# Transformer block with sparse attention, memory cross-attention and squared-ReLU feed-forward layers

A Trainium2 kernel in Tile, and a series of changes to it. Each change is traced through the code, then its result is given.

The kernel runs one transformer block over 1024 rows: projections, sparse attention (`nsa` and `dsa`), cross-attention to a memory, and a squared-ReLU feed-forward part. Many matmuls split their operands into a rounded `F32R` part and a remainder and add three products in one PSUM bank. The work is written as Python generators: `attend` makes the attention outputs and stores them in `oT_dr`, while `fill` projects the second half of the rows and then runs `four_tiles` and `mlp` on the first four row tiles. Weights, activations and small intermediates come from rings of tagged tiles, and the keys and values of the memory pass through the DRAM tiles `KX` and `VX`. Tile places the semaphores from the reads and writes it traces, and a tile waits for a slot of its tag until the readers of an earlier tile are done.

## The inputs

The reference program's inputs, by name, type and shape:

~~~text
x: float32 [1, 1024, 1024]
mem: float32 [1, 256, 1024]
norm1_g: float32 [1, 1024]
w_in: float32 [1, 1024, 1760]
dsa_cq_g: float32 [1, 256]
dsa_ckv_g: float32 [1, 128]
w_dsa_uq: float32 [1, 256, 512]
w_dsa_ukv: float32 [1, 128, 128]
w_idx_q: float32 [1, 256, 512]
idx_k_ln_g: float32 [1, 64]
idx_k_ln_b: float32 [1, 64]
dsa_qn_g: float32 [1, 64]
dsa_kn_g: float32 [1, 64]
nsa_cmp_pe: float32 [1, 2, 32, 64]
w_nsa_cmp: float32 [1, 2, 32, 64, 64]
nsa_qn_g: float32 [1, 64]
nsa_kn_g: float32 [1, 3, 64]
w_out: float32 [1, 1024, 1024]
norm2_g: float32 [1, 1024]
mem_norm_g: float32 [1, 1024]
w_xq: float32 [1, 1024, 512]
w_xk: float32 [1, 1024, 512]
w_xv: float32 [1, 1024, 512]
xq_norm_g: float32 [1, 128]
xk_norm_g: float32 [1, 128]
w_xo: float32 [1, 512, 1024]
norm3_g: float32 [1, 1024]
w_ff_in: float32 [1, 1024, 4096]
w_ff_out: float32 [1, 4096, 1024]
~~~

## The kernel

This version passes the check below. Parts that the changes do not touch are left out, as marked.

~~~python
import math
from contextlib import ExitStack, contextmanager
import numpy as np
import concourse.bass as bass
import concourse.tile as tile
from concourse import mybir
F32 = mybir.dt.float32
F32R = mybir.dt.float32r
BF16 = mybir.dt.bfloat16
U32 = mybir.dt.uint32
I32 = mybir.dt.int32
I16 = mybir.dt.int16
U16 = mybir.dt.uint16
AF = mybir.ActivationFunctionType
ALU = mybir.AluOpType
AX = mybir.AxisListType
PSUM = bass.MemoryType.PSUM
DRAM = bass.MemoryType.DRAM
P = 128
L = 1024
DM = 1024
NT = L // P
PARTS = ((0, 4), (4, 4))
EPS = 1e-6
BIG = 1e30
TOPK = 256
IDX_SCALE = 8 ** -0.5 * 64 ** -0.5
XSCALE = 128 ** -0.5
NCMP = 63
KG = 2
NS = 4
G = 3
RINGS = {
# ... lines 34 to 41 left out
PSUMS = {"p1": {"D": 4, "M": 3, "C": 1}, "main": {"S": 2, "PT": 2, "PV": 1, "D": 2, "M": 1}}
TAGS = {"p1": ("D", "M", "C"), "p2": ("D", "M", "D"), "dn": ("D", "M"), "d2": ("S", "PT"), "d3": ("D", "M")}
PLAN_HEAD = ("ag", "av")
PLAN_MAIN = ("ag",)
PLAN_TAIL = ("ag", "av")
SLC, WIN, DSA, IDX = 0, 2, 4, 5
_INS = ["x", "mem", "norm1_g", "w_in", "dsa_cq_g", "dsa_ckv_g", "w_dsa_uq", "w_dsa_ukv", "w_idx_q", "idx_k_ln_g",
        "idx_k_ln_b", "dsa_qn_g", "dsa_kn_g", "nsa_cmp_pe", "w_nsa_cmp", "nsa_qn_g", "nsa_kn_g", "w_out", "norm2_g",
        "mem_norm_g", "w_xq", "w_xk", "w_xv", "xq_norm_g", "xk_norm_g", "w_xo", "norm3_g", "w_ff_in", "w_ff_out"]
def shape_constants():
# ... lines 52 to 65 left out
    return {
        "c_ident": np.eye(P, dtype=np.float32),
        "c_trig": np.ascontiguousarray(np.concatenate([cos, s2], 1).reshape(NT, P, 96).transpose(1, 0, 2)),
        "c_ctab": np.tile(np.stack([c2[end], s2[end]], 1), (2, 1, 1)),
# ... lines 70 to 72 left out
TC_ARGS = {"schedule_with_timeline_sim": True}
PACES = (1.5, 1.35, 1.35, 1.75, 1.75)
REST = 70.0
def drain(gen):
    for _ in gen:
        pass
# ... lines 79 to 128 left out
def chain(*gens):
    for x in gens:
        yield from x
def alternate(*streams):
    streams = list(streams)
    i = 0
    while streams:
        i %= len(streams)
        w = next(streams[i], None)
        if w is None:
            streams.pop(i)
        else:
            i += 1
            yield w
# ... lines 143 to 150 left out
def build(nc, tc, I, C, out):
    v, s, g, te = nc.vector, nc.scalar, nc.gpsimd, nc.tensor
    ctx = ExitStack()
    W = {n: I[n][0] for n in I}
    cst = ctx.enter_context(tc.tile_pool(name="cst", bufs=1))
    dr = ctx.enter_context(tc.tile_pool(name="dr", bufs=1, space=DRAM))
    psum = {"pool": None, "n": None}
    at_pool = tc.tile_pool(name="at", bufs=1, side="right", reuse_waits="tile")
    at = at_pool.__enter__()
    sp_pool = tc.tile_pool(name="sp", bufs=1, side="right", reuse_waits="tile")
    srow = sp_pool.__enter__()
    pre_pool = tc.tile_pool(name="pre", bufs=1, reuse_waits="tile")
    pre = pre_pool.__enter__()
    p1_pool, p1_psum = tc.tile_pool(name="p1", bufs=1, reuse_waits="tile"), tc.tile_pool(name="ps1", bufs=1, space=PSUM)
    p1 = p1_pool.__enter__()
    psum.update(pool=p1_psum.__enter__(), n=PSUMS["p1"])
    def pst(tag, shape):
        return psum["pool"].tile(shape, F32, tag=tag, name="ps" + tag, bufs=psum["n"][tag],
                                 padded_shape=[P, 512 // int(np.prod(shape[2:]))] + list(shape[2:]))
    def ring(pool, tag, shape, dt=F32):
        n = RINGS[pool.name if isinstance(pool.name, str) else "dn"][tag]
        return pool.tile(shape, dt, tag=tag, name=tag, bufs=n)
    def row(ap):
        return ap[None, :]
    def const(name, shape, pool=cst):
        t = pool.tile(shape, F32, tag=name, name=name)
        nc.sync.dma_start(t, C[name])
        return t
    def const16(name, shape):
        t = at.tile(shape, BF16, tag=name, name=name)
        f = ring(p1, "x4", shape)
        nc.sync.dma_start(f, C[name])
        v.tensor_copy(t, f)
        return t
    def bcast(name, src, w):
        t = cst.tile([P, w], F32, tag=name, name=name)
        nc.sync.dma_start(t, src.to_broadcast([P, w]))
        return t
    def swap(x):
        return halves(x)[..., ::-1, :]
    def halves(x):
        if len(x.shape) == 2:
            return x.rearrange("p (j i) -> p j i", j=2)
        return x.rearrange("p h (j i) -> p h j i", j=2)
    def mm(o, a, b, start, stop):
        te.matmul(o, a, b, start=start, stop=stop)
    def small(pool, tag, w, dt=F32, bufs=2, p=P):
        return pool.tile([p, w], dt, tag=tag, name=tag, bufs=bufs)
    late = {"x": ring(p1, "x4", [P, DM]), "g": p1.tile([P, DM], F32, tag="g", name="g")}
# ... lines 200 to 202 left out
    mhalf = cst.tile([P, 1], F32, tag="mhalf", name="mhalf")
    v.memset(mhalf, -0.5)
    def rsqrt_of(pool, ss, n, w, tag):
        ms = small(pool, tag + "ms", w)
        v.tensor_scalar(ms, ss, 1.0 / n, EPS, op0=ALU.mult, op1=ALU.add)
        r = small(pool, tag + "r", w)
        g.tensor_tensor(r, ms, mhalf[:, 0:1].to_broadcast([P, w]), op=ALU.pow)
        return r
    def split_ps(src, hi, lo):
        late["round"] = s.activation(hi, src, AF.Copy).ins
        late["split"] = v.tensor_tensor(lo, src, hi, op=ALU.subtract).ins
# ... lines 214 to 224 left out
    def load_w(pool, shape, *srcs):
        raw = ring(pool, "wraw", shape)
        for dst, src in srcs:
            nc.sync.dma_start(dst(raw), src)
        hi, lo = ring(pool, "whi", shape, F32R), ring(pool, "wlo", shape, F32R)
        split_w(raw, hi, lo)
        return hi, lo
    made, behind = {}, []
    def keep_behind(n):
        while len(behind) > n:
            for dst, src in behind.pop(0):
                nc.sync.dma_start(dst, src.bitcast(F32))
    def keep_split(key, ws):
        kept = [dr.tile(list(w.shape), F32, tag=f"W{a}{key[0]}_{key[1]}", name=f"W{a}{key[0]}_{key[1]}") for a, w in enumerate(ws)]
        made[key] = kept
        behind.append(list(zip(kept, ws)))
        keep_behind(4)
    ORDER = {4: (0, 1), 0: (2, 0), 1: (1, 2), 5: (0, 1), 6: (2, 0), 2: (1, 2), 3: (1, 2)}
    def load_split(pool, chunk, h):
        where = ORDER[chunk][h]
        got = []
        for k in (2 * h, 2 * h + 1):
            srcs = made[chunk, k]
            if where == 0:
                both = pre.tile([P, 2, KG, 256], F32R, tag="w", name="w", bufs=2)
# ... lines 250 to 257 left out
    def load_whole(pool, shape, *srcs):
        wholes["i"] += 1
        raw = ring(pool, ("whi", "wlo")[wholes["i"] % 2], shape)
        for dst, src in srcs:
            nc.sync.dma_start(dst(raw), src)
        return [raw]
    turns = {"i": 0}
    banks = {}
    def bank(pool, shape):
        turns["i"] += 1
        tags = banks[pool.name]
        return pst(tags[turns["i"] % len(tags)], shape)
    def to_T(pool, x_t, xs, nk, tags=None):
        for c in range(0, nk, 4):
            m = min(4, nk - c)
# ... lines 273 to 281 left out
            else:
                v.tensor_copy(xs[0][:, c:c + m, :], pt)
    def norm_T(pool, x_t, gb, xs, after):
        ss = small(at, "nss", 1)
        xn = ring(pool, "x4", [P, DM])
# ... lines 287 to 289 left out
        for c in range(0, DM, 512):
            cs = slice(c, c + 512)
            v.scalar_tensor_tensor(xn[:, cs], x_t[:, cs], r[:, 0:1], gb[:, cs], op0=ALU.mult, op1=ALU.mult)
            to_T(pool, xn[:, cs], [x[:, c // P:c // P + 4] for x in xs], 4)
    def norm_T2(pool, x_t, gb, xs, tags=None):
        ss = small(pool, "nss", 1)
        s.activation(xs[0], x_t.rearrange("p (k c) -> p k c", c=P), AF.Square, accum_out=ss)
# ... lines 297 to 301 left out
    LAST_FIRST = (4, 5, 6, 7, 0, 1, 2, 3)
    def weights(pool, xs, nk, wsrc, parts, chunk=None, ks=None):
        w = sum(n for _, n in parts)
        if chunk is not None and (chunk, 0) in made:
            for h in range(nk // KG // 2):
                yield from load_split(pool, chunk, h)
            return
        for k0 in (ks or range(nk))[::KG]:
            kn = min(KG, nk - k0)
            srcs, o = [], 0
            for c0, n in parts:
                srcs.append((lambda r, o=o, n=n: r[:, :, o:o + n],
                             wsrc[k0 * P:(k0 + kn) * P, c0:c0 + n].rearrange("(k p) n -> p k n", p=P)))
                o += n
            ws = load_w(pool, [P, kn, w], *srcs) if len(xs) == 2 else load_whole(pool, [P, kn, w], *srcs)
            if chunk is not None:
                keep_split((chunk, k0 // KG), ws)
            for k in range(kn):
                yield [x[:, k, :] for x in ws]
    def gemm(pool, xs, nk, nt, wsrc, chunks, consume, begun=None, keep=None, ks=None):
        for ci, parts in enumerate(chunks):
            w = sum(n for _, n in parts)
            gr = begun[ci] if begun and ci < len(begun) else list(
                weights(pool, xs, nk, wsrc, parts, None if keep is None else keep + ci, ks))
            for t in range(nt):
                pt = pst(TAGS[pool.name][0], [P, w])
                for i, k in enumerate(ks or range(nk)):
                    if len(xs) == 1:
                        mm(pt, xs[0](t, k), gr[i][0], i == 0, i == nk - 1)
                        continue
                    wh, wl = gr[i]
                    xh, xl = xs[0](t, k), xs[1](t, k)
                    mm(pt, xh, wh, i == 0, False)
                    mm(pt, xh, wl, False, False)
                    mm(pt, xl, wh, False, i == nk - 1)
                consume(ci, t, pt)
                yield nk * (5 - len(xs)) * w / 2400.0
    def row_by_row(pool, xs, nk, nt, wsrc, chunks, consume):
        gs = [list(weights(pool, xs, nk, wsrc, parts)) for parts in chunks]
        for t in range(nt):
            for ci, (parts, gr) in enumerate(zip(chunks, gs)):
                yield from gemm(pool, [lambda _, k, x=x, t=t: x(t, k) for x in xs], nk, 1, wsrc, [parts],
                                lambda c, u, pt, ci=ci, t=t: consume(ci, t, pt), [gr])
    def xT(pool, nt, whole=False):
        parts = [pool.tile([P, DM // P, nt * P], F32 if whole else F32R, tag="x" + n, name="x" + n)
                 for n in ("h" if whole else "hl")]
        return (parts, [lambda t, k, x=x: x[:, k, t * P:(t + 1) * P] for x in parts],
                lambda t: [x[:, :, t * P:(t + 1) * P] for x in parts])
    def gain(pool, src, tag="x4"):
        gb = ring(pool, tag, [P, DM])
        nc.sync.dma_start(gb, row(src).to_broadcast([P, DM]))
        return gb
    def gain2(pool, src):
        gs = [ring(pool, "h", [P, 512]) for _ in range(2)]
        for i, gb in enumerate(gs):
            nc.sync.dma_start(gb, row(src[i * 512:(i + 1) * 512]).to_broadcast([P, 512]))
        return gs
    qraw = [[[dr.tile([P, n, 256], F32, tag=f"q{k}{t}{c}", name=f"q{k}{t}{c}") for c in range(2)] for t, n in PARTS]
            for k in range(3)]
    oT_dr = [[dr.tile([P, 4, P], F32, tag=f"o{t}{c}", name=f"o{t}{c}") for c in range(2)] for t in range(NT)]
    KX = [[dr.tile([P, 2, 256], F32R, tag=f"KX{a}{c}", name=f"KX{a}{c}") for c in range(2)] for a in range(2)]
    VX = [[dr.tile([P, 2, 256], F32R, tag=f"VX{a}{c}", name=f"VX{a}{c}") for c in range(2)] for a in range(2)]
    x2_dr = [dr.tile([P, DM], F32, tag=f"x2{t}", name=f"x2{t}") for t in range(NT)]
    ahead = {0: late["x"]}
    def load_x(x_t, t):
        return nc.sync.dma_start(x_t, I["x"][0, t * P:(t + 1) * P, :])
# ... lines 368 to 375 left out
    def constants(pool):
        pc, kg = [pool.tile([P, 512], F32, tag="pc", name="pc", bufs=2) for _ in range(2)]
# ... lines 378 to 388 left out
    def project(pool, part, late, st):
# ... lines 390 to 408 left out
        KT = []
# ... lines 410 to 422 left out
        def consume(ci, t, pt):
            T = t0 + t
# ... lines 425 to 456 left out
            if ci in (5, 6):
                b = ci - 5
                V = st["V"][b]
                s.activation(kraw[t][:, 2 * b:2 * b + 2, :], pt[:, :128].rearrange("p (a d) -> p a d", d=64), AF.Copy)
                split_ps(pt[:, 128:256].rearrange("p (a d) -> p a d", d=64), V[:, T, :, 0, :], V[:, T, :, 1, :])
        def w_in(chunks, first, begun=None):
            return gemm(pool, xf, DM // P, nt, W["w_in"], chunks,
                        lambda ci, t, pt: consume(ci + first, t, pt), begun and [begun], first)
        def consume_kv(ci, t, pt):
            s.activation(kraw[t][:, DSA, :], pt[:, :64], AF.Copy)
            split_ps(pt[:, 64:128], st["Vd"][:, t0 + t, 0, :], st["Vd"][:, t0 + t, 1, :])
        def k_prep():
            for t in range(nt):
                T = t0 + t
# ... lines 471 to 513 left out
        if whole:
            wkv = [[pool.tile([P, P], F32, tag="wkv", name="wkv")]]
# ... lines 516 to 525 left out
        if not whole:
            late["q"] = pre.tile([P, 4, 64], F32, tag="q", name="q")
            nc.sync.dma_start(late["q"], qraw[1][0][0][:, 0, :].rearrange("p (h d) -> p h d", d=64))
            keep_behind(0)
        def up(k, name):
            xs = [lambda t, k, c=c: c[:, t, k, :] for c in cq]
            chunks = [[(0, 256)], [(256, 256)]]
            begun = [list(weights(pool, xs, 2, W[name], parts)) for parts in chunks] if whole else None
            return gemm(pool, xs, 2, nt, W[name], chunks, lambda ci, t, pt: stage_q(k, ci, t, pt), begun)
# ... lines 535 to 537 left out
    def compress(pool, part, KT, pe, st, ctab):
# ... lines 539 to 541 left out
        for kv in range(2):
# ... lines 543 to 564 left out
            if kv == 0:
# ... lines 566 to 578 left out
                Kc = st["Kc"][part] = at.tile([P, 2, 64], F32R, tag="Kc", name="Kc", bufs=len(PARTS))
                s.activation(Kc, p3, AF.Copy)
                v.tensor_tensor(Kc[64:128], p3[64:128], Kc[64:128], op=ALU.subtract)
            else:
                Vc = st["Vc"][part] = at.tile([P, 2, 2, 64], F32R, tag="Vc", name="Vc", bufs=len(PARTS))
# ... lines 584 to 589 left out
    def part_of(t):
        return max(i for i, (a, _) in enumerate(PARTS) if a <= t)
    def q_prep(aw, t, kind, hg):
# ... lines 593 to 600 left out
        if kind == 2:
            A, B = cos[:, t, None, None, :].to_broadcast([P, 4, 2, 32]), sin[:, t, :]
        else:
# ... lines 604 to 606 left out
            A, B = halves(tab[:, 0, :])[:, None, :, :].to_broadcast([P, 4, 2, 32]), tab[:, 1, :]
# ... lines 608 to 619 left out
        qh = aw.tile([P, 4, P], F32R, tag=own[0], name=own[0], bufs=own[2])
        ql = aw.tile([P, 4, P], F32R, tag=own[1], name=own[1], bufs=own[2])
# ... lines 622 to 626 left out
    def chunks_of(n):
        if n <= 4:
            return [(0, n)]
        a = (n + 1) // 2
        return [(0, a), (a, n - a)]
# ... lines 632 to 691 left out
    def scores(aw, qh, ql, K, kt0, nk, mask, gate):
        sums = small(aw, "sums", 2)
        Ss = []
        for hh in range(2):
            S = small(srow, "S", L, bufs=NS)[:, :nk * P]
# ... lines 697 to 717 left out
    def values(aw, pv, Ss, V, kt0, nk, first, last):
        for c in range(0, nk, 2):
# ... lines 720 to 724 left out
            ph = aw.tile([P, 2, 2, P], F32R, tag="ph", name="ph", bufs=2)[:, :n]
            pl = aw.tile([P, 2, 2, P], F32R, tag="pl", name="pl", bufs=2)[:, :n]
# ... lines 727 to 732 left out
    def finish(aw, t, c, pv):
        oc = small(aw, "oc", 256)[0:64].rearrange("p (h q) -> p h q", h=2)
        s.activation(oc, pv[64:128], AF.Copy)
        v.tensor_tensor(oc, pv[0:64], oc, op=ALU.add)
        nc.sync.dma_start(oT_dr[t][c // 4][:, c % 4, :].rearrange("(h d) q -> d h q", h=2), oc)
    def pair(qh, ql, p):
        i = 2 * p
        return [qh[:, i + a, :] for a in range(2)], [ql[:, i + a, :] for a in range(2)]
    def causal_mask(t):
        return lambda c, n: causal[:, 512 - n * P:] if c + n == t + 1 else None
    def gate_of(st, t, h0, n, br):
        return st["gi"][:, t, :].rearrange("p (h b) -> p h b", b=3)[:, h0:h0 + n, br]
    def nsa(aw, st, t):
        kt0 = max(0, t - 4)
        def win_mask(c, n):
            if kt0 + c + n == t + 1:
                return causal[:, 512 - n * P:]
            return window[:, :n * P] if c == 0 and t >= 4 else None
        def cmp_scores(q, hg, p):
            a = pair(*q, p)
            sp = pst("S", [P, 2, 64])
            S = small(aw, "cS", P, bufs=1).rearrange("p (h n) -> p h n", h=2)
# ... lines 755 to 772 left out
        def cmp_values(pv, hg, S):
# ... lines 774 to 776 left out
            ph = aw.tile([P, 2, 2, P], F32R, tag="ph", name="cph", bufs=2)[:, 0]
# ... lines 778 to 784 left out
                def start(S, acc=acc, hg=hg):
                    acc.append(pst("PV", [P, 2, P]))
                    cmp_values(acc[0], hg, S)
# ... lines 788 to 790 left out
                    def sc(q, b=b, kt=kt, mk=mk, nk=nk, hg=hg, p=p):
                        return scores(aw, *pair(*q, p), lambda c, e: st["K"][:, 2 * b + hg, c * P:e * P], kt, nk, mk,
                                      gate_of(st, t, hg * 4 + 2 * p, 2, b + 1))
                    def va(Ss, b=b, kt=kt, nk=nk, hg=hg, p=p, acc=acc):
                        values(aw, acc[0], Ss, lambda k: st["V"][b][:, k, hg, :, :].rearrange("p l d -> p (l d)"),
                               kt, nk, False, b == 1)
                        if b == 1:
                            finish(aw, t, 4 + hg * 2 + p, acc[0])
                    units.append((0.25 * nk, sc, 0.45 * nk, va))
            yield (lambda hg=hg: q_prep(aw, t, 1, hg)), units
    def dsa(aw, st, t):
        for hg in range(2):
            units = []
            for p in range(2):
                def sc(q, p=p):
                    mk = causal_mask(t)
                    if t >= 2:
                        mk = lambda c, n: st["dm"][t][:, c * P:(c + n) * P]
                    return scores(aw, *pair(*q, p), lambda c, e: st["K"][:, DSA, c * P:e * P], 0, t + 1, mk, None)
                def va(Ss, hg=hg, p=p):
                    pv = pst("PV", [P, 2, P])
                    values(aw, pv, Ss, lambda k: st["Vd"][:, k, :, :].rearrange("p l d -> p (l d)"), 0, t + 1, True, True)
                    finish(aw, t, hg * 2 + p, pv)
                units.append((0.25 * (t + 1), sc, 0.45 * (t + 1), va))
# ... lines 815 to 835 left out
    def tile_work(t):
        return 4 * (1.2 + 0.7 * (t + 1) + 0.7 * min(t + 1, 5)) + 4 * 0.7 * (t + 1) + 2.8
    def attend(aw, st):
        main = attention(aw, st)
        held = []
        def of_tile(t):
            while True:
                x = held.pop() if held else next(main, None)
                if x is None:
                    return
# ... lines 846 to 858 left out
    def memory(pool):
# ... lines 860 to 863 left out
        def norms():
            both = pool.tile([P, 2, DM], F32, tag="xh", name="xh")
# ... lines 866 to 873 left out
            for t in range(2):
# ... lines 875 to 880 left out
                for c in range(2):
                    cs = slice(c * 512, (c + 1) * 512)
                    v.scalar_tensor_tensor(xn[:, cs], rows[t][c], r[:, 0:1], gbm[:, cs], op0=ALU.mult, op1=ALU.mult)
                    to_T(pool, xn[:, cs], [mT[c][:, :, t * P:(t + 1) * P]], 4)
                yield 1.0
        def consume_v(ci, t, pt):
            hl = ring(pool, "relu", [P, 2, 256], F32R)
            split_ps(pt, hl[:, 0, :], hl[:, 1, :])
            for a in range(2):
                g.dma_start(VX[a][ci][:, t, :], hl[:, a, :])
        def consume_k(ci, t, pt):
# ... lines 892 to 902 left out
            for a in range(2):
                g.dma_start(KX[a][ci][:, :, t * P:(t + 1) * P], hl[:, a])
        return (norms(),) + tuple(gemm(pool, xf, DM // P, 2, W[name], [[(0, 256)], [(256, 256)]], consume)
                                  for name, consume in (("w_xk", consume_k), ("w_xv", consume_v)))
    def residual_add(x2):
        def add_to(ci, t, pt):
            w = pt.shape[-1]
            dst = x2[t][:, ci * w:(ci + 1) * w]
            v.tensor_tensor(dst, pt, dst, op=ALU.add)
        return add_to
    def norm_of(*a):
        norm_T2(*a)
        yield 1.0
    def heads(pool, nt, xo_of, stepwise=False):
        kx, pts, items, prs = {}, {}, [], {}
        def consume_q(ci, t, pt):
            if t == 0:
                kx["k", ci] = stored(KX, ci)
            items.append(memory_item(ci, t, pt))
            next(items[-1])
            if not stepwise and (ci, t) == (1, nt - 1):
                drain(steps())
        def steps():
            for x in items:
                next(x)
            yield 0.0
            kx["v", 0] = stored(VX, 0)
            for x in items[:nt]:
                next(x)
            yield 0.0
            for x in items[nt:]:
                next(x)
            yield 0.0
            kx["v", 1] = stored(VX, 1)
# ... lines 937 to 939 left out
        def stored(src, ci):
            hl = [ring(pool, "h", [P, 2, 256], F32R) for _ in range(2)]
            for a in range(2):
                g.dma_start(hl[a], src[a][ci])
            return hl
        def memory_item(ci, t, pt):
# ... lines 946 to 959 left out
            yield 1
            sp = pst(TAGS[pool.name][0], [P, 2, 256])
            for h in range(2):
                mm(sp[:, h, :], qhl[:, 0, h, :], kh[:, h, :], True, False)
# ... lines 964 to 977 left out
        def memory_values(ci, us):
# ... lines 979 to 981 left out
            for h in range(2):
                p2 = pst(TAGS[pool.name][1], [P, 2, n])
                for k in range(2):
                    for i, t in enumerate(us):
# ... lines 986 to 988 left out
                split.append((ph, pl))
            pv = pst(TAGS[pool.name][0], [P, 2, n])
            for h, (ph, pl) in enumerate(split):
                hs = slice(h * P, (h + 1) * P)
                for k in range(2):
                    mm(pv[:, h, :], vh[:, k, hs], ph[:, k, :], k == 0, False)
# ... lines 995 to 999 left out
            else:
                s.activation(dst[0], pv, AF.Copy)
        return consume_q, steps()
    def between(pool, t0, nt, x2s, keep, res=None, room=None):
        parted, four = res is not None, [[(c * 256, 256)] for c in range(4)]
        if parted:
            o_of = [[ring(pool, "b4", [P, 8, P], F32R) for a in range(2)] for t in range(nt)]
            rows = [lambda t, k, a=a: o_of[t][a][:, k, :] for a in range(2)]
            first = [list(weights(pool, rows, 8, W["w_out"], four[0], None, LAST_FIRST))]
            for t in range(nt):
                for c in (1, 0):
# ... lines 1011 to 1013 left out
        else:
            o_of = [room[0][:, t] for t in range(nt)]
            first = [[[room[1][:, c, k, :]] for k in LAST_FIRST] for c in range(2)]
            for c in range(2):
                for k in range(0, 8, KG):
                    nc.sync.dma_start(room[1][:, c, k:k + KG, :], W["w_out"][k * P:(k + KG) * P, c * 256:(c + 1) * 256]
                                      .rearrange("(k p) n -> p k n", p=P))
            rows = [lambda t, k: o_of[t][:, k, :]]
# ... lines 1022 to 1027 left out
        add_to = residual_add(x2)
        yield from gemm(pool, rows, 8, nt, W["w_out"], four, add_to, first, None, LAST_FIRST)
        if room:
            xf, xt_of = [lambda t, k: room[2][:, k, t * P:(t + 1) * P]], lambda t: [room[2][:, :, t * P:(t + 1) * P]]
        else:
            xs = [[ring(pool, "b4", [P, 8, P], F32R) for a in range(2)] for t in range(nt)]
            xf, xt_of = [lambda t, k, a=a: xs[t][a][:, k, :] for a in range(2)], lambda t: xs[t]
        gb2 = gain2(pool, W["norm2_g"])
        for t in range(nt):
# ... lines 1037 to 1041 left out
        consume_q, _ = heads(pool, nt, lambda ci: [x[:, ci * 2:ci * 2 + 2, :] for x in xo])
        yield from gemm(pool, xf, 8, nt, W["w_xq"], [[(0, 256)], [(256, 256)]], consume_q)
        if not keep and "res" in late:
            kept = [ring(late["res"], "b4", [P, DM]) for t in range(nt)]
            x2s.update((t0 + t, kept[t]) for t in range(nt))
            def add_to(ci, t, pt):
                cs = slice(ci * 256, (ci + 1) * 256)
                v.tensor_tensor(kept[t][:, cs], pt, x2[t][:, cs], op=ALU.add)
        by_tile = [lambda t, k, x=x: x[:, k, t * P:(t + 1) * P] for x in xo]
        last = (row_by_row if "res" in late else gemm)(pool, by_tile, 4, nt, W["w_xo"], four, add_to)
        yield from last
        for t in range(nt):
            if keep:
                x2s[t0 + t] = x2[t]
            elif t0 + t not in x2s:
                nc.sync.dma_start(x2_dr[t0 + t], x2[t])
    def four_tiles(pool, x2, made):
        four = [[(c * 256, 256)] for c in range(4)]
        room = pool.tile([P, 4, DM], F32, tag="xl", name="xl")
        gb2 = [room[:, 3, c * 512:(c + 1) * 512] for c in range(2)]
        begun = {}
        def begin(t):
            o = room[:, t % 2].rearrange("p (k n) -> p k n", n=P)
            for c in (1, 0):
                nc.sync.dma_start(o[:, c * 4:c * 4 + 4, :], oT_dr[t][c])
            if t == 0:
                for u in range(2):
                    x2[u] = ring(pool, "b4", [P, DM])
                    nc.sync.dma_start(x2[u], I["x"][0, u * P:(u + 1) * P, :])
                nc.sync.dma_start(room[:, 3], row(W["norm2_g"]).to_broadcast([P, DM]))
            elif t > 1:
                x2[t] = ring(pool, "b4", [P, DM])
                nc.sync.dma_start(x2[t], I["x"][0, t * P:(t + 1) * P, :])
            return [lambda _, k: o[:, k, :]]
        def add(t):
            return lambda ci, _, pt: residual_add(x2)(ci, t, pt)
        def rows_out(t, first=None):
            yield from gemm(pool, begin(t), 8, 1, W["w_out"], four, add(t), first, None, LAST_FIRST)
        def normed(t):
            return norm_of(pool, x2[t], gb2, xt_of(t))
        def memory_heads(t0):
            if t0 == 0:
                xo = room[:, 2].rearrange("p (k n) -> p k n", k=4)
                xo_of = lambda ci: xo[:, ci * 2:ci * 2 + 2, :]
            else:
                xs = [ring(pool, "h", [P, 2, 2 * P]) for _ in range(2)]
                xo_of = lambda ci: xs[ci]
            consume_q, made["steps", t0] = heads(pool, 2, lambda ci: [xo_of(ci)], True)
            yield from gemm(pool, [lambda t, k: xf[0](t0 + t, k)], 8, 2, W["w_xq"], [[(0, 256)], [(256, 256)]], consume_q)
            rows = [lambda t, k: xo_of(k // 2)[:, k % 2, t * P:(t + 1) * P]]
            made["xo", t0] = gemm(pool, rows, 4, 2, W["w_xo"], four, lambda ci, t, pt: residual_add(x2)(ci, t0 + t, pt))
        mem_norms, keys, values = memory(pool)
        out0 = rows_out(0)
        yield next(out0)
        yield from alternate(mem_norms, out0)
        _, xf, xt_of = xT(pool, 4, True)
        yield from keys
        yield from values
        yield 1, PACES[1]
        yield from alternate(rows_out(1), normed(0))
        yield from normed(1)
        yield from memory_heads(0)
        yield 2, PACES[2]
        yield from alternate(made.pop(("steps", 0)), rows_out(2))
        yield from made.pop(("xo", 0))
        yield 3, PACES[2]
        yield from alternate(rows_out(3), normed(2))
        yield from normed(3)
        yield from memory_heads(2)
        yield from made.pop(("steps", 2))
        yield from alternate(made.pop(("xo", 2)), pre_norms(pool, made, x2))
    def pre_norms(pool, made, x2s):
        made["x"] = xT(pool, 4)
        made["g"] = gain2(pool, W["norm3_g"])
        for t in range(2):
            yield from norm_of(pool, x2s[t], made["g"], made["x"][2](t))
    def mlp(pool, t0, nt, x2s, made):
        x2 = [x2s[t0 + t] for t in range(nt)]
        add_to = residual_add(x2)
        (xh, xl), _, xt_of = made["x"]
        def other_norms():
            for t in range(2, nt):
                norm_T2(pool, x2[t], made["g"], xt_of(t))
                yield 1.0
        def feature(pt, gr, f, cols):
            fs = slice(f * P, (f + 1) * P)
            for k in range(8):
                wh, wl = gr[k]
                mm(pt[:, cols], wh[:, fs], xh[:, k, cols], k == 0, False)
                mm(pt[:, cols], wl[:, fs], xh[:, k, cols], False, False)
                mm(pt[:, cols], wh[:, fs], xl[:, k, cols], False, k == 7)
        def first_half(pts, gr):
            for f in range(2):
                feature(pts[f], gr, f, slice(0, 2 * P))
                yield 1.3 * 2
        banks[pool.name] = ("D", "D", "M")
        for f4 in range(8):
            hs = []
            for f2 in range(2):
                gr = []
                for k0 in range(0, 8, KG):
                    c0 = (f4 * 4 + f2 * 2) * P
                    hi, lo = load_w(pool, [P, KG, 256], (lambda r: r, W["w_ff_in"][k0 * P:(k0 + KG) * P, c0:c0 + 256]
                                                         .rearrange("(k p) n -> p k n", p=P)))
                    gr += [(hi[:, k, :], lo[:, k, :]) for k in range(KG)]
                pts = None
                if f4 == f2 == 0:
                    pts = [pst("D", [P, nt * P]) for _ in range(2)]
                    yield from alternate(first_half(pts, gr), other_norms())
                for f in range(2):
                    pt = pts[f] if pts else bank(pool, [P, nt * P])
                    feature(pt, gr, f, slice(2 * P if pts else 0, nt * P))
                    r = ring(pool, "relu", [P, nt * P])
                    s.activation(r, pt, AF.Relu)
                    s.activation(r, r, AF.Square)
                    hh, hl = ring(pool, "h", [P, nt * P], F32R), ring(pool, "h", [P, nt * P], F32R)
                    g.tensor_scalar(hh, r, 1.0, 1.0, op0=ALU.mult, op1=ALU.mult)
                    g.tensor_tensor(hl, r, hh, op=ALU.subtract)
                    hs.append((hh, hl))
                    yield 1.3 * (2 if pts else nt)
            for c in range(2):
                gr = []
                for k in range(4):
                    r0 = (f4 * 4 + k) * P
                    gr.append(load_w(pool, [P, 512], (lambda r: r, W["w_ff_out"][r0:r0 + P, c * 512:(c + 1) * 512])))
                for t in range(nt):
                    pt = bank(pool, [P, 512])
                    ts_ = slice(t * P, (t + 1) * P)
                    for f in range(4):
                        hh, hl = hs[f]
                        wh, wl = gr[f]
                        mm(pt, hh[:, ts_], wh, f == 0, False)
                        mm(pt, hh[:, ts_], wl, False, False)
                        mm(pt, hl[:, ts_], wh, False, f == 3)
                    add_to(c, t, pt)
                    if f4 == 7:
                        nc.sync.dma_start(out[0, (t0 + t) * P:(t0 + t + 1) * P, c * 512:(c + 1) * 512],
                                          x2[t][:, c * 512:(c + 1) * 512])
                    yield 2.6
    def mlp_tail(pool, res, x2s, t0, gb3, before_rest, open_wide):
        x2 = {}
        (xh, xl), _, xt_of = xT(pool, 4)
        def start(t):
            if t0 + t in x2s:
                x2[t] = x2s[t0 + t]
            else:
                x2[t] = ring(res, "b4", [P, DM])
                nc.sync.dma_start(x2[t], x2_dr[t0 + t])
            norm_T2(pool, x2[t], gb3, xt_of(t), ("M", "PT") if t > 1 else None)
        def features(f4, ts):
            cols = slice(ts[0] * P, (ts[-1] + 1) * P)
            for f2 in range(2):
                gr = []
                for k0 in range(0, 8, 4):
                    c0 = (f4 * 4 + f2 * 2) * P
                    raw = ring(pool, "wraw", [P, 4, 256])
                    nc.sync.dma_start(raw, W["w_ff_in"][k0 * P:(k0 + 4) * P, c0:c0 + 256].rearrange("(k p) n -> p k n", p=P))
                    for k in range(0, 4, 2):
                        hi, lo = ring(pool, "whi", [P, 2, 256], F32R), ring(pool, "wlo", [P, 2, 256], F32R)
                        split_w(raw[:, k:k + 2, :], hi, lo)
                        gr += [(hi[:, i, :], lo[:, i, :]) for i in range(2)]
                for f in range(2):
                    pt = bank(pool, [P, len(ts) * P])
                    fs = slice(f * P, (f + 1) * P)
                    for k in range(8):
                        wh, wl = gr[k]
                        mm(pt, wh[:, fs], xh[:, k, cols], k == 0, False)
                        mm(pt, wl[:, fs], xh[:, k, cols], False, False)
                        mm(pt, wh[:, fs], xl[:, k, cols], False, k == 7)
                    yield pt
        def down(pt, hs, ws, us):
            for f, ((hh, hl), (wh, wl)) in enumerate(zip(hs, ws)):
                mm(pt, hh[:, us], wh, f == 0, False)
                mm(pt, hh[:, us], wl, False, False)
                mm(pt, hl[:, us], wh, False, f == len(hs) - 1)
        def group(f4, ts, last):
            hs = []
            for pt in features(f4, ts):
                n = len(ts) * P
                r = ring(pool, "relu", [P, n])
# ... lines 1222 to 1228 left out
            for c in range(2):
                cs = slice(c * 512, (c + 1) * 512)
                ws = []
                for k in range(0, 4, 2):
                    raw = ring(pool, "wraw", [P, 2, 512])
                    r0 = (f4 * 4 + k) * P
                    nc.sync.dma_start(raw, W["w_ff_out"][r0:r0 + 256, cs].rearrange("(k p) n -> p k n", p=P))
                    for i in range(2):
# ... lines 1237 to 1239 left out
                for t in ts:
                    pt = bank(pool, [P, 512])
                    down(pt, hs, ws, slice((t - ts[0]) * P, (t - ts[0] + 1) * P))
                    v.tensor_tensor(x2[t][:, cs], pt, x2[t][:, cs], op=ALU.add)
                    if last:
                        nc.sync.dma_start(out[0, (t0 + t) * P:(t0 + t + 1) * P, cs], x2[t][:, cs])
                    yield 2.6
        def seven(wide, f4, sums, fresh, behind_norms):
            raws = []
            for i in range(2):
                raw = ring(wide, "w", [P, 8, 512])
                for r, at_ in enumerate((slice(0, 8, 7), slice(1, 4, 2))):
                    r0 = (f4 * 4 + 2 * i + r) * P
                    nc.sync.dma_start(raw[:, at_, :], W["w_ff_out"][r0:r0 + P, :].rearrange("p (c n) -> p c n", c=2))
                raws.append(raw)
            T = {"B11": 0, "B21": 1, "T1": 2, "B22": 3, "T2": 4, "T3": 5, "T4": 6, "B12": 7}
# ... lines 1256 to 1264 left out
            def split_h(x, names):
                n = len(names)
                hh, hl = [ring(wide, "h" + z, [P, 2, 256], F32R) for z in "hl"]
                g.tensor_scalar(hh[:, 0:n, :], x[:, 0:n, :], 1.0, 1.0, op0=ALU.mult, op1=ALU.mult)
                g.tensor_tensor(hl[:, 0:n, :], x[:, 0:n, :], hh[:, 0:n, :], op=ALU.subtract)
                hs[-1].update({nm: (hh[:, u, :], hl[:, u, :]) for u, nm in enumerate(names)})
            for pt in features(f4, (0, 1, 2, 3)):
                r = ring(pool, "relu", [P, 512])
                s.activation(r, pt, AF.Relu)
# ... lines 1274 to 1295 left out
            for a, b, to in (("A11", "B11", "P1"), ("A12", "B21", (0, 0)), ("S1", "T1", "P5"), ("S4", "B22", (0, 1)),
                             ("S3", "T3", "P7"), ("S2", "T2", "P6"), ("A22", "T4", (2, 0))):
                ws = operand(b)
                for j in range(2):
                    pt = bank(pool, [P, 512])
                    down(pt, [h[a] for h in hs], ws, slice(j * P, (j + 1) * P))
                    if to in sums and fresh:
                        v.tensor_copy(sums[to][j], pt)
# ... lines 1304 to 1308 left out
            def add(dst, src):
                v.tensor_tensor(dst, src, dst, op=ALU.add)
# ... lines 1311 to 1317 left out
        for t in (0, 1):
            start(t)
            yield 1.0
        for f4 in range(G):
            yield from group(f4, (0, 1), False)
        drain(before_rest)
        for t in (2, 3):
# ... lines 1325 to 1328 left out
        def behind_norms(fresh):
            with ExitStack() as both:
                for ins in normed if fresh else ():
                    both.enter_context(tc.issue_after(ins))
                yield
        sums = {x: [wide.tile([P, 512], F32, tag=f"{x}{j}", name=f"{x}{j}") for j in range(2)] for x in ("P1", "P5", "P6", "P7")}
        for f4 in range(G, 8):
            yield from seven(wide, f4, sums, f4 == G, behind_norms)
        yield from alternate(group(0, (2, 3), False), combine(sums))
        for t in (0, 1):
            nc.sync.dma_start(out[0, (t0 + t) * P:(t0 + t + 1) * P, :], x2[t])
        for f4 in range(1, G):
            yield from group(f4, (2, 3), f4 == G - 1)
    def pe_stack():
        pe = p1.tile([P, 2, 32], F32, tag="pe", name="pe")
        pe2 = ring(p1, "relu", [P, 2, 2, 64])
        for j in range(2):
            nc.sync.dma_start(pe2[0:32, :, j, :], W["nsa_cmp_pe"].rearrange("k l d -> l k d"))
        pp = pst("M", [P, 2, 32])
        for kv in range(2):
            te.transpose(pp[:, kv, :], pe2[0:32, kv, :, :].rearrange("p a d -> p (a d)"), ident[0:32, 0:32])
        s.activation(pe, pp, AF.Copy)
        return pe
    st = {
        "K": at.tile([P, 6, L], F32R, tag="K", name="K"),
        "V": [at.tile([P, NT, 2, 2, 64], F32R, tag=f"V{b}", name=f"V{b}") for b in range(2)],
        "Vd": at.tile([P, NT, 2, 64], F32R, tag="Vd", name="Vd"),
        "Kc": {},
        "Vc": {},
        "cT": [at.tile([64, 2, 64], F32, tag=f"cT{kv}", name=f"cT{kv}") for kv in range(2)],
        "cb": [at.tile([64, 1], F32, tag=f"cb{kv}", name=f"cb{kv}") for kv in range(2)],
        "wi": at.tile([P, NT, 8], F32, tag="wi", name="wi"),
        "gi": at.tile([P, NT, 24], F32, tag="gi", name="gi"),
# ... lines 1362 to 1368 left out
    for _ in range(PARTS[0][1]):
        next(head)
    trig = const("c_trig", [P, NT, 96], at)
    cos, sin = trig[:, :, 0:32], trig[:, :, 32:96]
    qg = at.tile([P, 3, 64], F32, tag="qg", name="qg")
# ... lines 1374 to 1377 left out
    qgs = at.tile([P, 3, 64], F32, tag="qgs", name="qgs")
# ... lines 1379 to 1383 left out
    late["pe"] = pe_stack()
    drain(head)
    plan["w"] = PLAN_MAIN
    p1_psum.__exit__(None, None, None)
    p1_pool.__exit__(None, None, None)
    psum.update(pool=ctx.enter_context(tc.tile_pool(name="ps", bufs=1, reuse_waits="tile", space=PSUM)), n=PSUMS["main"])
    aw_pool = tc.tile_pool(name="aw", bufs=1, side="right", reuse_waits="tile")
    dn_pool = tc.tile_pool(name="dn", bufs=1, reuse_waits="tile")
    aw = aw_pool.__enter__()
    projected = []
    late["x2s"] = {}
    def fill():
        for part in range(1, len(PARTS)):
            with tc.tile_pool(name="p2", bufs=1, reuse_waits="tile") as p2:
                yield from project(p2, part, late, st)
            projected.append(part)
        pre_pool.__exit__(None, None, None)
        dn = dn_pool.__enter__()
        yield 0, PACES[0]
        x2s, made = {}, {}
        yield from four_tiles(dn, x2s, made)
        yield 3, PACES[3]
        yield from mlp(dn, 0, 4, x2s, made)
        yield 5, PACES[4]
        rows = dn.tile([P, 2, 8 * 256], F32, tag="xh", name="xh")
        room = [rows[:, 0, :].rearrange("p (t k n) -> p t k n", t=2, k=8),
                dn.tile([P, 2, 8, 256], F32, tag="xl", name="xl"), rows[:, 1, :].rearrange("p (k n) -> p k n", k=8)]
        yield from between(dn, 4, 2, late["x2s"], False, None, room)
    rest = fill()
    together(attend(aw, st), rest, projected)
    aw_pool.__exit__(None, None, None)
    sp_pool.__exit__(None, None, None)
    at_pool.__exit__(None, None, None)
    res_pool = tc.tile_pool(name="res", bufs=1, side="right", reuse_waits="tile")
    res = late["res"] = res_pool.__enter__()
    gb3 = [ring(res, "g", [P, 512]) for _ in range(2)]
    for i, gb in enumerate(gb3):
        nc.sync.dma_start(gb, row(W["norm3_g"][i * 512:(i + 1) * 512]).to_broadcast([P, 512]))
    d2_pool = tc.tile_pool(name="d2", bufs=1, side="right", reuse_waits="tile")
# ... lines 1423 to 1429 left out
    d3_pool = tc.tile_pool(name="d3", bufs=1, reuse_waits="tile")
    d3 = d3_pool.__enter__()
    d4_pool = tc.tile_pool(name="d4", bufs=1, side="right", reuse_waits="tile")
    def open_wide():
        d2_pool.__exit__(None, None, None)
        return d4_pool.__enter__()
    drain(alternate(last, mlp_tail(d3, res, x2s, 4, gb3, last, open_wide)))
    d4_pool.__exit__(None, None, None)
    d3_pool.__exit__(None, None, None)
    res_pool.__exit__(None, None, None)
    ctx.close()
def kernel(**inputs):
# ... lines 1442 to 1445 left out
    for name in _INS:
        a = np.ascontiguousarray(inputs[name])
        arrays[f"in_{name}_dram"] = a
        I[name] = nc.dram_tensor(f"in_{name}_dram", a.shape, mybir.dt.from_np(a.dtype), kind="ExternalInput").ap()
    for name, a in shape_constants().items():
        a = np.ascontiguousarray(a)
        arrays[f"in_{name}_dram"] = a
        C[name] = nc.dram_tensor(f"in_{name}_dram", a.shape, mybir.dt.from_np(a.dtype), kind="ExternalInput").ap()
    out = nc.dram_tensor("out_0_dram", (1, L, DM), F32, kind="ExternalOutput").ap()
# ... lines 1455 to 1459 left out
~~~

## The check

Each version is built for the chip and then run in the instruction-level simulator with its race detector on. The run must end, and the outputs must be finite and agree with the reference within bounds. A version can fail by a data race (a PSUM bank conflict among them), a semaphore race, a deadlock, NaN or inf, wrong values, a read of memory that it has not written, or a refusal by the build. The simulator fills memory that was never written with NaN and refuses most reads of bytes that still belong to an earlier tile. Tile gives a tile its slot at its first write; tiles of one tag take their slots in the order in which the code first writes them, while other ready work may be reordered; a deadlock over slots is found when the kernel is built.

## Change 1, to the kernel above

~~~diff
--- before.py
+++ after.py
@@ -1096,7 +1096,6 @@
         yield from alternate(mem_norms, out0)
         _, xf, xt_of = xT(pool, 4, True)
         yield from keys
-        yield from values
         yield 1, PACES[1]
         yield from alternate(rows_out(1), normed(0))
         yield from normed(1)
~~~

The change deletes the line `yield from values` from `four_tiles` and leaves the rest of the generator as it is. Two things are to be checked: whether the `whi` and `wlo` tiles that `load_whole` takes in turn still get their slots in an order without a cycle, and whether every `VX` tile that `stored(VX, ci)` loads has been written by then.

`wholes["i"]` picks `whi` or `wlo` for each tile of `load_whole`. With `KG = 2`, a chunk of eight k blocks takes four such tiles, two of each tag, so the two chunks of `values` account for eight. Dropping an even number leaves the tag of every later call unchanged, and the matmuls that read those eight tiles go with them. Each remaining tile waits for the same tile as before or for an earlier one, so this place closes no circle.

`mem_norms, keys, values = memory(pool)` only creates the third generator, and `gemm` runs nothing until it is advanced. Its consumer is `consume_v`, whose `g.dma_start(VX[a][ci][:, t, :], hl[:, a, :])` fills the DRAM tiles. With the line gone, `values` is never advanced, and those eight DMAs are never traced.

The second step of `memory_heads(0)` still runs `kx["v", 0] = stored(VX, 0)`, which begins by loading `VX[0][0]`. There is no traced write to order it behind, so it reads the simulator's NaN fill across the whole `[P, 2, 256]` tile. On a chip it would load leftover HBM bytes.

Verdict: it produces NaN or inf.

Result: the version produced NaN or inf.

~~~text
NonfiniteError: VX00_115 has 65536 nan elements, 100%
~~~

## Change 2, to the kernel above

This one passes the check and is taken as given; a later change starts from it.

~~~diff
--- before.py
+++ after.py
@@ -1065,6 +1065,7 @@
             for c in (1, 0):
                 nc.sync.dma_start(o[:, c * 4:c * 4 + 4, :], oT_dr[t][c])
             if t == 0:
+                made["first"] = [list(weights(pool, [None], 8, W["w_out"], four[0], None, LAST_FIRST))]
                 for u in range(2):
                     x2[u] = ring(pool, "b4", [P, DM])
                     nc.sync.dma_start(x2[u], I["x"][0, u * P:(u + 1) * P, :])
@@ -1075,8 +1076,9 @@
             return [lambda _, k: o[:, k, :]]
         def add(t):
             return lambda ci, _, pt: residual_add(x2)(ci, t, pt)
-        def rows_out(t, first=None):
-            yield from gemm(pool, begin(t), 8, 1, W["w_out"], four, add(t), first, None, LAST_FIRST)
+        def rows_out(t):
+            xs = begin(t)
+            yield from gemm(pool, xs, 8, 1, W["w_out"], four, add(t), made.pop("first", None), None, LAST_FIRST)
         def normed(t):
             return norm_of(pool, x2[t], gb2, xt_of(t))
         def memory_heads(t0):
@@ -1096,13 +1098,15 @@
         yield from alternate(mem_norms, out0)
         _, xf, xt_of = xT(pool, 4, True)
         yield from keys
-        yield from values
         yield 1, PACES[1]
         yield from alternate(rows_out(1), normed(0))
         yield from normed(1)
         yield from memory_heads(0)
         yield 2, PACES[2]
-        yield from alternate(made.pop(("steps", 0)), rows_out(2))
+        steps = made.pop(("steps", 0))
+        yield next(steps)
+        yield from values
+        yield from alternate(steps, rows_out(2))
         yield from made.pop(("xo", 0))
         yield 3, PACES[2]
         yield from alternate(rows_out(3), normed(2))
~~~

## Change 3, to the kernel above

~~~diff
--- before.py
+++ after.py
@@ -1102,7 +1102,8 @@
         yield from normed(1)
         yield from memory_heads(0)
         yield 2, PACES[2]
-        yield from alternate(made.pop(("steps", 0)), rows_out(2))
+        yield from alternate(values, made.pop(("steps", 0)))
+        yield from rows_out(2)
         yield from made.pop(("xo", 0))
         yield 3, PACES[2]
         yield from alternate(rows_out(3), normed(2))
~~~

The change keeps `values` after `keys`, passes the same generator again to `alternate` together with the steps of the first two tiles, and runs `rows_out(2)` after them. Two things are to be checked: whether `alternate` runs every remaining step when `values` has already been consumed, and whether the tiles that `begin(2)` now writes after the steps get their slots without a cycle.

`yield from values` after `keys` has already run that generator to its end. In `alternate`, the first `next(streams[i], None)` therefore returns `None`, and `streams.pop(i)` leaves the steps alone in the list. The steps yield `0.0`, and the test is `w is None`, so a zero does not stop them. The loop runs until the steps end, and the eight DMAs of `consume_v` into `VX` stand ahead of both `stored` calls.

`begin(2)` loads into `room[:, 0]`, part of a tile that already has its slot; the steps' output `xo` is `room[:, 2]`. `x2[2]` is the third `b4` tile of `x2`, and `mlp(dn, 0, 4, x2s, made)` keeps four in use together, so `b4` has room.

Taking the chunks of `rows_out(2)` out from between the steps only removes tiles the steps contend with. Once they end, `made["xo", 0]` reads nothing of `heads` but `xo`. Each chunk of `rows_out(2)` needs two `whi`, two `wlo` and one `D` bank, which `residual_add` reads before the yield. No wait points forward, so no circle forms.

Verdict: it passes the check.

Result: the version passed the check.

## Change 4, on top of change 2

~~~diff
--- before.py
+++ after.py
@@ -1148,13 +1148,14 @@
                     hi, lo = load_w(pool, [P, KG, 256], (lambda r: r, W["w_ff_in"][k0 * P:(k0 + KG) * P, c0:c0 + 256]
                                                          .rearrange("(k p) n -> p k n", p=P)))
                     gr += [(hi[:, k, :], lo[:, k, :]) for k in range(KG)]
-                pts = None
-                if f4 == f2 == 0:
-                    pts = [pst("D", [P, nt * P]) for _ in range(2)]
-                    yield from alternate(first_half(pts, gr), other_norms())
                 for f in range(2):
-                    pt = pts[f] if pts else bank(pool, [P, nt * P])
-                    feature(pt, gr, f, slice(2 * P if pts else 0, nt * P))
+                    pt = bank(pool, [P, nt * P])
+                    fs = slice(f * P, (f + 1) * P)
+                    for k in range(8):
+                        wh, wl = gr[k]
+                        mm(pt, wh[:, fs], xh[:, k, :], k == 0, False)
+                        mm(pt, wl[:, fs], xh[:, k, :], False, False)
+                        mm(pt, wh[:, fs], xl[:, k, :], False, k == 7)
                     r = ring(pool, "relu", [P, nt * P])
                     s.activation(r, pt, AF.Relu)
                     s.activation(r, r, AF.Square)
@@ -1162,7 +1163,7 @@
                     g.tensor_scalar(hh, r, 1.0, 1.0, op0=ALU.mult, op1=ALU.mult)
                     g.tensor_tensor(hl, r, hh, op=ALU.subtract)
                     hs.append((hh, hl))
-                    yield 1.3 * (2 if pts else nt)
+                    yield 1.3 * nt
             for c in range(2):
                 gr = []
                 for k in range(4):
@@ -1403,7 +1404,7 @@
             projected.append(part)
         pre_pool.__exit__(None, None, None)
         dn = dn_pool.__enter__()
-        yield 0, PACES[0]
+        yield 0, PACES[1]
         x2s, made = {}, {}
         yield from four_tiles(dn, x2s, made)
         yield 3, PACES[3]
~~~

The change replaces the split first group of `mlp`, which ran beside `other_norms`, with the full-width matmul loop for every group, and sets the first pace in `fill` to `PACES[1]`. Two things are to be checked: whether the new pace leaves the slots shared with `attend` free of a cycle, and whether all `nt` tiles' columns of `xh` and `xl` are written before those matmuls.

`yield 0, PACES[1]` hands up 1.35 where 1.5 stood. It takes no tile and reorders nothing inside either generator. `aw` and `dn` are separate pools; in the shared `ps` pool the printed attention code takes `S` and `PV`, while `TAGS["dn"]` names `D` and `M`. The outcome is decided at the second place, which no pace touches.

`pre_norms` creates `made["x"] = xT(pool, 4)`: `xh` and `xl` of `[P, 8, 512]`. Its loop `for t in range(2)` writes only columns 0 to 255. Columns 256 to 511, tiles 2 and 3, belong to `other_norms`, which the version it starts from advanced beside `first_half`. Now `other_norms` is defined in `mlp` and never called.

The first new matmul, `mm(pt, wh[:, fs], xh[:, k, :], k == 0, False)`, reads all 512 columns. `dn` has `bufs=1`, so this `xh` sits in the slot of the `xh` made by `xT(pool, 4, True)` in `four_tiles`, and its upper columns still hold that tile's bytes. The read is refused there, before any matmul reaches `xl`. A chip would multiply the stale rows into tiles 2 and 3.

Verdict: it reads memory that it has not written, or goes out of bounds.

Result: the version read memory that it had not written, or went out of bounds.

~~~text
RuntimeError: Attempt to read data for sbuf tensor xh_8533 (id: 1554) accessed memory that's potentially conflicting with
  - xh_5590 (line 346, 
~~~
